# A change to a kernel

A Trainium2 kernel in Tile. Each change is traced through the code before it is run; then its result is given, and at the end why.

## The inputs

From the reference program:

~~~python
D_MODEL = 1024
BATCH = 1
SEQ = 1024
DEPTH = 2
N_HEADS = D_MODEL // 128
QK_NOPE_DIM = 64
QK_ROPE_DIM = 32
QK_HEAD_DIM = QK_NOPE_DIM + QK_ROPE_DIM
V_HEAD_DIM = 64
ATTN_WIDTH = N_HEADS * V_HEAD_DIM
Q_LORA_RANK = D_MODEL // 4
KV_LORA_RANK = D_MODEL // 4
ROPE_THETA = 10000.0
Q_BLOCK = 128
FOURIER_WIDTH = D_MODEL // 2
FOURIER_GROUP_DIM = 128
N_FOURIER_GROUPS = FOURIER_WIDTH // FOURIER_GROUP_DIM
N_BRANCHES = 2
NORM_EPS = 1e-6
IN_WIDTH = (Q_LORA_RANK + KV_LORA_RANK + QK_ROPE_DIM + ATTN_WIDTH
            + 2 * FOURIER_WIDTH + N_BRANCHES * D_MODEL)
DEPTH_2 = 1
D_MIX = D_MODEL
ATT_HEADS = 8
ATT_HEAD_DIM = 64
ATT_WIDTH = ATT_HEADS * ATT_HEAD_DIM
KV_LATENT = 128
IDX_HEADS = 8
IDX_DIM = 32
TOPK_MAX = 256
SSM_WIDTH = D_MIX - ATT_WIDTH
GROUP_CH = 16
N_GROUPS = SSM_WIDTH // GROUP_CH
STATE = 64
DT_MIN = 0.001
DT_MAX = 0.1
LN_EPS = 1e-5
RMS_EPS = 1e-6
DEEPNORM_ALPHA = (2 * DEPTH_2) ** 0.25
DEEPNORM_BETA = (8 * DEPTH_2) ** -0.25
def setup_inputs(seed=0):
    out = dict(first_inputs(seed))
    for name, value in second_inputs(seed + 1).items():
        if name != "x":
            out[name + "_2"] = value
    return out
def setup_inputs(seed=0):
    import zlib
    import numpy as np
    out = dict(_drawn_inputs(seed))
    spreads = {}
    factors = {'norm_g': 4.479,
     'q_latent_g': 8.0,
     'kv_latent_g': 8.0,
     'w_uq': 3.597,
     'w_ukv': 3.25,
     'q_head_g': 8.0,
     'k_head_g': 8.0,
     'w_attn_proj': 3.245,
     'b_merge': 8.0,
     'kv_norm_g_2': 8.0,
     'w_uk_2': 3.288,
     'w_uv_2': 2.678,
     'log_dt_2': 64.0,
     'a_re_2': 64.0,
     'a_im_2': 64.0,
     'b_re_2': 64.0,
     'b_im_2': 64.0,
     'c_re_2': 64.0,
     'c_im_2': 64.0,
     'b_glu_2': 64.0,
     'ln_b_2': 5.699}
    for name, (base, spread) in spreads.items():
        noise = np.random.default_rng([zlib.crc32(name.encode()), seed]).standard_normal(out[name].shape)
        drawn = base * np.exp(spread * noise) if base else spread * noise
        out[name] = __import__('jax').numpy.asarray(drawn.astype(out[name].dtype))
    for name, factor in factors.items():
        out[name] = (out[name] * factor).astype(out[name].dtype)
    return out
~~~

## The kernel

This version passes the check below. Parts that the changes do not touch are left out, as marked.

~~~python
import math
from contextlib import ExitStack
import numpy as np
import concourse.bass as bass
import concourse.tile as tile
from concourse import mybir
from concourse._compat import with_exitstack
from concourse.masks import make_identity
F32 = mybir.dt.float32
F32R = mybir.dt.float32r
I32 = mybir.dt.int32
BF16 = mybir.dt.bfloat16
U16 = mybir.dt.uint16
AF = mybir.ActivationFunctionType
OP = mybir.AluOpType
AX = mybir.AxisListType
S = 1024
D = 1024
NT = 8
H = 8
DK = 96
LAYERS = 2
NSLOT = 44
NMID = 9
TICK = 3.0
S5WAIT = 8
EARLY = 3
DIRECT = 2
PREF = 48
ORDER = (2, 3, 6, 7, 0, 1, 4, 5)
def _round12(a):
    b = np.ascontiguousarray(a, np.float32).view(np.uint32).astype(np.uint64)
    b = ((b + 0x7FF + ((b >> 12) & 1)) >> 12) << 12
    return b.astype(np.uint32).view(np.float32)
C_HI, C_LO, C_CF, C_SF, C_COS, C_SIN, C_ALT, C_END = 0, 2048, 4096, 4224, 4352, 4608, 4864, 5120
def shape_tables():
    t = np.arange(256)
    r = np.arange(256)
    kinds = []
    for fn, odd in ((np.cos, 0), (np.cos, 1), (np.sin, 0), (np.sin, 1)):
        ph = (t[:, None] * (2 * r[None, :] + odd)) % 1024
        kinds.append(fn(2 * np.pi * ph / 1024).astype(np.float32))
    dft = np.stack(kinds).reshape(4, 2, 128, 256).transpose(2, 0, 1, 3).reshape(128, 2048)
    hi = _round12(dft)
    lo = dft - hi
    c = np.arange(128)
    ph = 2 * np.pi * ((c[:, None] * c[None, :]) % 128) / 128
    sc = 1.0 / math.sqrt(S * 128)
    cf = (np.cos(ph) * sc).astype(np.float32)
    sf = (np.sin(ph) * sc).astype(np.float32)
    inv = np.float32(10000.0) ** (-np.arange(16, dtype=np.float32) / np.float32(16))
    ang = np.arange(S, dtype=np.float32)[:, None] * inv[None, :]
    cos = np.cos(ang.astype(np.float64)).astype(np.float32)
    sin = np.sin(ang.astype(np.float64)).astype(np.float32)
    cos2 = np.concatenate([cos, cos], 1).reshape(8, 128, 32).transpose(1, 0, 2).reshape(128, 256)
    sin2 = np.concatenate([-sin, sin], 1).reshape(8, 128, 32).transpose(1, 0, 2).reshape(128, 256)
    alt = np.broadcast_to(np.where(np.arange(256) % 2 == 0, 1.0, -1.0).astype(np.float32), (128, 256))
    return np.ascontiguousarray(np.concatenate([hi, lo, cf, sf, cos2, sin2, alt], 1), np.float32)
class Weights:
    def __init__(self, k):
        self.k = k
        self.chunks = []
        self.loaded = self.cut = self.used = 0
        self.raw = {}
        self.parts = {}
        self.on_act, self.depth = False, 3
    def add(self, *subs):
        self.chunks.append(subs)
    def load(self, upto):
        k = self.k
        while self.loaded < min(upto, len(self.chunks)):
            n = self.loaded
            self.raw[n] = []
            for shape, dmas in self.chunks[n]:
                t = k.s([128] + list(shape), F32, "wraw")
                for dst, src in dmas:
                    k.nc.sync.dma_start(dst(t), src)
                self.raw[n].append(t)
            self.loaded += 1
# ... lines 80 to 95 left out
    def get(self):
        n = self.used
        self.split(n + 1)
        self.load(n + self.depth)
        self.used += 1
        return self.parts.pop(n)
    def ahead(self):
        self.split(self.used + 1)
    def take(self):
        n = self.used
        self.load(n + 1)
        self.used = self.cut = n + 1
        self.load(n + self.depth)
        return self.raw.pop(n)
class Kernel:
    def __init__(self, ctx, tc, a, out):
        self.ctx, self.tc, self.a, self.out = ctx, tc, a, out
        self.nc = tc.nc
        e = ctx.enter_context
        self.cp = e(tc.tile_pool(name="consts", bufs=1))
        self.wp = e(tc.tile_pool(name="work", bufs=1))
        self.pp = e(tc.tile_pool(name="psum", bufs=1, space=bass.MemoryType.PSUM))
        self.dp = e(tc.tile_pool(name="spill", bufs=1, space=bass.MemoryType.DRAM))
        self.n = 0
        self.W = Weights(self)
    def nm(self, name):
        self.n += 1
        return f"{name}_{self.n}"
    def s(self, shape, dt=F32, name="s"):
        return self.wp.tile(shape, dt, tag="s", bufs=NSLOT, name=self.nm(name))
    def m(self, shape, dt=F32, name="m"):
        return self.wp.tile(shape, dt, tag="m", bufs=NMID, name=self.nm(name))
    def sm(self, shape, dt=F32, name="sm"):
        return self.wp.tile(shape, dt, tag="sm", bufs=24, name=self.nm(name))
    def c(self, shape, dt=F32, name="c"):
        return self.cp.tile(shape, dt, name=self.nm(name))
    def A(self, shape, dt=F32):
        return self.pp.tile(shape, dt, tag="A", bufs=2, name=self.nm("pA"))
    def B(self, shape, dt=F32):
        return self.pp.tile(shape, dt, tag="B", bufs=4, name=self.nm("pB"))
    def dram(self, shape, name):
        return self.dp.tile(shape, F32, name=self.nm(name))
# ... lines 138 to 145 left out
        for _ in range(3):
# ... lines 147 to 155 left out
    def split_ps(self, hi, lo, ps):
        self.nc.scalar.activation(hi, ps, AF.Copy)
        self.nc.vector.tensor_tensor(lo, ps, hi.bitcast(F32), op=OP.subtract)
    def mm3(self, ps, terms, first=True, last=True):
        mm = []
        for sh, sl, mh, ml in terms:
            mm += [(sh, mh), (sh, ml), (sl, mh)]
        for i, (st, mv) in enumerate(mm):
            self.nc.tensor.matmul(ps, st, mv, start=first and i == 0, stop=last and i == len(mm) - 1)
    def setup(self):
        nc, a = self.nc, self.a
        self.ident = self.c([128, 128])
        make_identity(nc, self.ident)
        self.identr = self.c([128, 128], F32R)
        nc.vector.tensor_copy(self.identr, self.ident)
        self.hT = None
# ... lines 172 to 183 left out
        at = 0
# ... lines 185 to 217 left out
    def bcast(self, dst, vec, n):
        self.nc.sync.dma_start(dst, bass.AP(tensor=vec.tensor, offset=vec.offset, ap=[[0, 128], [1, n]]))
    def column(self, name, i, n=128):
        j = self.col[name] + i
        return self.cols[:n, j:j + 1]
    def wsub(self, src, k0, nk, c0, nc_):
        ap = src.rearrange("(k p) n -> p k n", p=128)[:, k0:k0 + nk, c0:c0 + nc_]
        return ([nk, nc_], [(lambda t: t, ap)])
    def wsub2(self, src, k0, nk, c0, c1):
        v = src.rearrange("(k p) n -> p k n", p=128)
        return ([nk, 2, 128], [(lambda t, j=j: t[:, :, j, :], v[:, k0:k0 + nk, c:c + 128])
                               for j, c in enumerate((c0, c1))])
# ... lines 230 to 243 left out
        for _ in range(2):
            for c in range(4):
                W.add(self.wsub(a["w_out"][l], 0, 4, 256 * c, 256), self.wsub(a["w_out"][l], 4, 4, 256 * c, 256))
    def act_tiles(self, name):
        return [[[None, None] for _ in range(2)] for _ in range(4)]
    def new_half(self, T, half, name):
        for p in range(4):
            T[p][half] = (self.s([128, 2, 512], F32R, name + "h"), self.s([128, 2, 512], F32R, name + "l"))
    def hT_at(self, T, kt, tok0, n):
        half, o = divmod(tok0, 512)
        hi, lo = T[kt // 2][half]
        return hi[:, kt % 2, o:o + n], lo[:, kt % 2, o:o + n]
    def norm_a(self, l, xs, spread=False):
        nc = self.nc
        ss = self.sm([128, 2])
# ... lines 259 to 282 left out
    def fm(self, T, parts, c0, half):
        ps = self.B([128, 512])
        terms = []
        kt = 0
        for hi, lo in parts:
            for k in range(hi.shape[1]):
                mh, ml = self.hT_at(T, kt, 512 * half, 512)
                terms.append((hi[:, k, c0:c0 + 128], lo[:, k, c0:c0 + 128], mh, ml))
                kt += 1
        self.mm3(ps, terms)
        return ps
    def tm(self, ps, T, parts, tok0, c0=None, n=None):
        terms = []
        kt = 0
        for hi, lo in parts:
            for k in range(hi.shape[1]):
                sh, sl = self.hT_at(T, kt, tok0, 128)
                terms.append((sh, sl, hi[:, k, :], lo[:, k, :]))
                kt += 1
        self.mm3(ps, terms)
    def stage_p1(self, l, T):
# ... lines 304 to 314 left out
        def post(half, cs, ss):
            r = self.rstd(ss, [4, 2], 1.0 / 256, 1e-6)
            cn = []
            for j in range(4):
                c = cs[j]
                for b in range(2):
                    sl = slice(256 * b, 256 * b + 256)
                    nc.vector.scalar_tensor_tensor(c[:, sl], c[:, sl], r[:, j, b:b + 1], latg[:, sl],
                                                   op0=OP.mult, op1=OP.mult)
                cn.append(c)
            return [(2 * half, cn[0:2]), (2 * half + 1, cn[2:4])]
        def trans(pair, cn):
            half, o = pair // 2, 256 * (pair % 2)
            for b, store in ((0, self.cqT), (1, self.ckvT)):
                if pair % 2 == 0:
                    store[half] = self.s([128, 2, 512], F32, "cT")
                ps = self.B([128, 2, 256])
                for k in range(2):
                    for j in range(2):
                        nc.tensor.transpose(ps[:, k, 128 * j:128 * j + 128],
                                            cn[j][:, 256 * b + 128 * k:256 * b + 128 * k + 128], self.ident)
                c = store[half]
                nc.scalar.activation(c[:, :, o:o + 256], ps, AF.Copy)
                if pair % 2 == 1:
                    d = self.dram([128, 1024], "cd")
                    nc.sync.dma_start(d, c.rearrange("p a b -> p (a b)"))
                    store[half] = d
        for half in range(2):
            ss = self.sm([128, 4, 2])
            cs = []
            for j in range(4):
                t = 4 * half + j
                if j % 2 == 0:
                    cpair = self.s([128, 2, 512], F32, "c")
                c = cpair[:, j % 2]
                p1 = self.B([128, 256])
                self.tm(p1, T, wq, 128 * t)
                nc.scalar.activation(c[:, 0:256], p1, AF.Square, accum_out=ss[:, j, 0:1])
                nc.scalar.activation(c[:, 0:256], p1, AF.Copy)
                p2 = self.B([128, 288])
                self.tm(p2, T, wkv, 128 * t)
                nc.scalar.activation(c[:, 256:512], p2[:, 0:256], AF.Square, accum_out=ss[:, j, 1:2])
                nc.scalar.activation(c[:, 256:512], p2[:, 0:256], AF.Copy)
                nc.scalar.activation(self.kpe[:, t, :], p2[:, 256:288], AF.Square, accum_out=ssk[:, t:t + 1])
                nc.scalar.activation(self.kpe[:, t, :], p2[:, 256:288], AF.Copy)
                cs.append(c)
                self.tick()
            if half == 0:
                self.W.ahead()
            for p in pend:
                trans(*p)
            pend = post(half, cs, ss)
            if half == 0:
                for f in self.rest:
                    f()
        self.p1_tail = lambda: [trans(*p) for p in pend]
    def rope_tables(self, l):
        nc, a = self.nc, self.a
        out = {}
        for name, f in (("q_head_g", DK ** -0.5), ("k_head_g", 1.0)):
            g = self.sm([128, 64])
            v = a[name][l]
            for o, lo, n in ((0, 64, 32), (32, 80, 16), (48, 64, 16)):
                self.nc.sync.dma_start(g[:, o:o + n], bass.AP(tensor=v.tensor, offset=v.offset + lo, ap=[[0, 128], [1, n]]))
            t = self.m([128, 2, 8, 32], F32, "rope")
            for j in range(2):
                nc.vector.scalar_tensor_tensor(t[:, j], self.rope[:, j], f,
                                               g[:, None, 32 * j:32 * j + 32].to_broadcast([128, 8, 32]),
                                               op0=OP.mult, op1=OP.mult)
            out[name[0]] = t
        return out
    def stage_fourier(self, l, T):
        nc = self.nc
        tabs = []
        for base in (C_HI, C_LO):
            row = []
            for j in range(2):
                t = self.s([128, 2, 2, 256], F32R, "dft")
                nc.gpsimd.dma_start(t.rearrange("p a b c -> p (a b c)"),
                                    self.a["tables"][:, base + 1024 * j:base + 1024 * j + 1024])
                row.append(t)
            tabs.append(row)
        def tab(part, kind, tt):
            return tabs[part][kind // 2][:, kind % 2, tt, :]
        self.Gd = []
        pend = []
        def dft(g, yh, yl, sp, zs):
            p1 = self.B([128, 512])
            p2 = self.B([128, 512])
            for ps, kinds in ((p1, (0, 1)), (p2, (2, 3))):
                for i, kind in enumerate(kinds):
                    self.mm3(ps[:, 256 * i:256 * i + 256],
                             [(yh[:, tt, kind, :], yl[:, tt, kind, :], tab(0, kind, tt), tab(1, kind, tt))
                              for tt in range(2)])
            p2s = self.m([128, 512], F32, "p2s")
            nc.scalar.activation(p2s[:, 0:256], p2[:, 0:256], AF.Copy)
            nc.vector.scalar_tensor_tensor(p2s[:, 256:512], self.alt, sp[:, 2:3], p2[:, 256:512], op0=OP.mult, op1=OP.add)
            p1e = self.m([128, 256], F32, "p1e")
            nc.vector.scalar_tensor_tensor(p1e, self.alt, sp[:, 0:1], p1[:, 0:256], op0=OP.mult, op1=OP.add)
            f = self.s([128, 1024], F32, "f")
            nc.vector.tensor_tensor(f[:, 0:512:2], p1e, p2s[:, 0:256], op=OP.subtract)
            nc.vector.tensor_tensor(f[:, 1:512:2], p1[:, 256:512], p2s[:, 256:512], op=OP.subtract)
            nc.vector.tensor_tensor(f[:, 1022:512:-2], p1e[:, 1:256], p2s[:, 1:256], op=OP.add)
            nc.vector.tensor_tensor(f[:, 1023:512:-2], p1[:, 256:512], p2s[:, 256:512], op=OP.add)
            nc.vector.tensor_copy(f[:, 512:513], sp[:, 1:2])
            G = self.s([128, 1024], F32, "G")
            nc.vector.tensor_tensor(G, f, zs, op=OP.mult)
            d = self.dram([128, 1024], "Gd")
            nc.sync.dma_start(d, G)
            self.Gd.append(d)
        for g in range(4):
            parts = [(h.rearrange("p k a b -> p k (a b)"), lo.rearrange("p k a b -> p k (a b)")) for h, lo in self.W.get()]
            u = self.s([128, 1024], F32, "u")
            for half in range(2):
                ps = self.fm(T, parts, 0, half)
                nc.scalar.activation(u[:, 512 * half:512 * half + 512], ps, AF.Copy)
                self.tick()
            if g == 0:
                self.p1_tail()
            upm = self.s([128, 2, 512], F32, "upm")
            rev = u[:, 1023:512:-1]
            nc.vector.tensor_tensor(upm[:, 0, 1:512], u[:, 1:512], rev, op=OP.add)
            nc.vector.tensor_tensor(upm[:, 1, 1:512], u[:, 1:512], rev, op=OP.subtract)
            fo = self.s([128, 4, 256], F32, "fold")
            pv, mv = upm[:, 0], upm[:, 1]
            nc.vector.tensor_tensor(fo[:, 0, 0:1], u[:, 0:1], u[:, 512:513], op=OP.add)
            nc.vector.tensor_tensor(fo[:, 1, 0:1], u[:, 0:1], u[:, 512:513], op=OP.subtract)
            nc.vector.memset(fo[:, 2:4, 0:1], 0.0)
            nc.vector.tensor_tensor(fo[:, 0, 1:256], pv[:, 1:256], pv[:, 511:256:-1], op=OP.add)
            nc.vector.tensor_tensor(fo[:, 1, 1:256], pv[:, 1:256], pv[:, 511:256:-1], op=OP.subtract)
            nc.vector.tensor_tensor(fo[:, 2, 1:256], mv[:, 1:256], mv[:, 511:256:-1], op=OP.subtract)
            nc.vector.tensor_tensor(fo[:, 3, 1:256], mv[:, 1:256], mv[:, 511:256:-1], op=OP.add)
            zs = self.s([128, 1024], F32, "zs")
            v = self.sm([128, 3])
            acc = self.sm([128, 1])
            nc.vector.scalar_tensor_tensor(zs[:, 0:256], fo[:, 0, :], 1.0, self.alt, op0=OP.mult, op1=OP.mult, accum_out=acc)
            nc.vector.tensor_copy(v[:, 0:1], pv[:, 256:257])
            nc.vector.tensor_tensor(v[:, 1:2], acc, pv[:, 256:257], op=OP.add)
            nc.vector.tensor_copy(v[:, 2:3], mv[:, 256:257])
            for half in range(2):
                ps = self.fm(T, parts, 128, half)
                z = zs[:, 512 * half:512 * half + 512]
                nc.scalar.activation(z, ps, AF.Sigmoid)
                nc.vector.tensor_tensor(z, ps, z, op=OP.mult)
                if half == 0:
                    if g < 3:
                        self.W.ahead()
                    if pend:
                        dft(*pend.pop())
                self.tick()
            py = self.A([128, 2, 4, 128])
            for tt in range(2):
                for kind in range(4):
                    nc.tensor.matmul(py[:, tt, kind, :], fo[:, kind, 128 * tt:128 * tt + 128],
                                     self.cf[:, 128 * (kind // 2):128 * (kind // 2) + 128], start=True, stop=True)
            px = self.B([128, 4])
            nc.tensor.matmul(px[:, 0:2], self.cf[:, 0:128], v[:, 0:2], start=True, stop=True)
            nc.tensor.matmul(px[:, 2:3], self.cf[:, 128:256], v[:, 2:3], start=True, stop=True)
            sp = self.sm([128, 3])
            nc.scalar.activation(sp, px[:, 0:3], AF.Copy)
            yh = self.s([128, 2, 4, 128], F32R, "yh")
            yl = self.s([128, 2, 4, 128], F32R, "yl")
            self.split_ps(yh, yl, py)
            self.tick()
            pend.append((g, yh, yl, sp, zs))
        self.fourier_tail = lambda: dft(*pend.pop())
    def combos(self, T):
        nc = self.nc
        self.X = {"00": [T[p][0] for p in (0, 1)], "10": [T[p][0] for p in (2, 3)], "11": [T[p][1] for p in (2, 3)],
                  "t1": [], "t2": [], "t3": [], "t4": []}
        sub, add = OP.subtract, OP.add
        def f(x):
            return x.bitcast(F32)
        def split(name, x):
            hi, lo = self.s([128, 2, 512], F32R, "xh"), self.s([128, 2, 512], F32R, "xl")
            nc.scalar.activation(hi, x, AF.Copy)
            nc.vector.tensor_tensor(lo, x, f(hi), op=sub)
            self.X[name].append((hi, lo))
        def tile():
            return self.s([128, 2, 512], F32, "xt")
        for p in range(2):
            (ah, al), (bh, bl) = T[p]
            (ch, cl), (dh, dl) = T[p + 2]
            v, g = nc.vector, nc.gpsimd
            t1, e = tile(), tile()
            v.tensor_tensor(t1, f(bh), f(ah), op=sub)
            g.tensor_tensor(e, f(bl), f(al), op=sub)
            yield
            v.tensor_tensor(t1, t1, e, op=add)
            split("t1", t1)
            yield
            t3, e = tile(), tile()
            v.tensor_tensor(t3, f(dh), f(bh), op=sub)
            g.tensor_tensor(e, f(dl), f(bl), op=sub)
            yield
            v.tensor_tensor(t3, t3, e, op=add)
            split("t3", t3)
            yield
            v.tensor_tensor(t1, f(dh), t1, op=sub)
            v.tensor_tensor(t1, t1, f(dl), op=add)
            split("t2", t1)
            yield
            v.tensor_tensor(t1, f(ch), t1, op=sub)
            v.tensor_tensor(t1, t1, f(cl), op=add)
            split("t4", t1)
            yield
    def stage_gates(self, l, T):
        nc = self.nc
        X = self.X
        self.Za, self.Gate = [], []
        sub, add = OP.subtract, OP.add
        def split(x):
            t = self.s([128, 2, 4, 128], F32R, "wp")
            nc.scalar.activation(t[:, 0], x, AF.Copy)
            nc.vector.tensor_tensor(t[:, 1], x, t[:, 0].bitcast(F32), op=sub)
            return t
# ... lines 531 to 545 left out
        def product(ps, w, name, first):
            x = X[name]
            n = 0
            for p in range(2):
                hi, lo = x[p]
                for k in range(2):
                    for a, b in ((0, hi), (0, lo), (1, hi)):
                        nc.tensor.matmul(ps, w[:, a, 2 * p + k, :], b[:, k, :], start=bool(first) and n == 0, stop=n == 11,
                                         skip_group_check=True)
                        n += 1
# ... lines 556 to 560 left out
            def act(j, h, src=None):
                oh = o[j][:, h]
                if i >= 2:
                    nc.scalar.activation(oh, oh if src is None else src, AF.Sigmoid,
                                         bias=self.column("b_merge", 16 * l + 2 * (i - 2) + j))
                elif src is None:
                    sg = self.s(list(oh.shape), F32, "sg")
                    nc.scalar.activation(sg, oh, AF.Sigmoid)
                    nc.gpsimd.tensor_tensor(oh, oh, sg, op=OP.mult)
                else:
                    nc.scalar.activation(oh, src, AF.Sigmoid)
                    nc.vector.tensor_tensor(oh, src, oh, op=OP.mult)
            def done(j):
                d = self.dram([128, 1024], "gd")
                nc.sync.dma_start(d, o[j])
                (self.Za if i < 2 else self.Gate).append(d)
            def put(j, h, bk, u):
                nc.vector.tensor_tensor(o[j][:, h], u, bank[bk], op=add)
# ... lines 579 to 601 left out
        def make(upto):
            while len(made) < min(upto, len(steps)):
                i, n = steps[len(made)]
                if n == 0:
                    gens[i] = weights()
                made.append(next(gens[i]))
        make(2)
        for s, (i, n) in enumerate(steps):
# ... lines 610 to 663 left out
        def fin_kv():
            s2 = self.sm([128, 8, 8])
            nc.gpsimd.tensor_tensor(s2, ssv, self.ssk[:, :, None].to_broadcast([128, 8, 8]), op=OP.add)
            rr = self.rstd(s2, [8, 8], 1.0 / DK, 1e-6, nc.vector)
            for t in range(NT):
                k = self.k[t]
                r = rr[:, t, :, None]
                nc.vector.tensor_tensor(k[:, :, 0:64], k[:, :, 0:64], r.to_broadcast([128, 8, 64]), op=OP.mult)
                nc.vector.tensor_tensor(k[:, :, 64:96], kr[:, t:t + 1, :].to_broadcast([128, 8, 32]),
                                        r.to_broadcast([128, 8, 32]), op=OP.mult)
# ... lines 674 to 686 left out
        def fin_q(half):
            for t in range(4 * half, 4 * half + 4):
                q = self.q[t]
                cq = tabs["q"][:, 0, t:t + 1, :].to_broadcast([128, 8, 32])
                sq_ = tabs["q"][:, 1, t:t + 1, :]
                tm = self.m([128, 8, 32], F32, "qrt")
                p = nc.gpsimd
                p.tensor_tensor(tm[:, :, 0:16], q[:, :, 80:96], sq_[:, :, 0:16].to_broadcast([128, 8, 16]), op=OP.mult)
                p.tensor_tensor(tm[:, :, 16:32], q[:, :, 64:80], sq_[:, :, 16:32].to_broadcast([128, 8, 16]), op=OP.mult)
                p.tensor_tensor(q[:, :, 64:96], q[:, :, 64:96], cq, op=OP.mult)
                p.tensor_tensor(q[:, :, 64:96], q[:, :, 64:96], tm, op=OP.add)
# ... lines 698 to 708 left out
    def stage_attention(self, l):
# ... lines 710 to 713 left out
        def head_t(h, what, half):
            src, g = (self.q, gq) if what == "q" else (self.k, gk)
            if half == 0:
                qk[h, what] = (self.s([96, 1024], F32R, what + "Th"), self.s([96, 1024], F32R, what + "Tl"))
            hi, lo = qk[h, what]
            ps = self.B([128, 512])
            for j in range(4):
                nc.tensor.transpose(ps[:96, 128 * j:128 * j + 128], src[4 * half + j][:, h, :], self.ident)
            sl = slice(512 * half, 512 * half + 512)
            nc.scalar.activation(hi[:, sl], ps[:96, :], AF.Copy, scale=g)
            nc.vector.scalar_tensor_tensor(lo[:, sl], ps[:96, :], g, hi[:, sl].bitcast(F32), op0=OP.mult, op1=OP.subtract)
        vh = {}
        def pair_v(hp):
            ts = [self.s([128, 4, 2, 128], F32R, "vh") for _ in range(2)]
            for t in range(NT):
                src = self.v[t][hp // 2][:, 2 * (hp % 2):2 * (hp % 2) + 2, :]
                dst = ts[t // 4][:, t % 4]
                nc.scalar.activation(dst[:, :, 0:64], src, AF.Copy)
                nc.gpsimd.tensor_tensor(dst[:, :, 64:128], src, dst[:, :, 0:64].bitcast(F32), op=OP.subtract)
            vh[hp] = ts
# ... lines 734 to 750 left out
        def trans(h, qt):
            p = st.pop((h, qt))
            if qt % 2 == 0:
                pt[h, qt // 2] = [(self.s([128, 4, 256], F32R, "pth"), self.s([128, 4, 256], F32R, "ptl")) for _ in range(2)]
            o = 128 * (qt % 2)
            for j in range(2):
                ps = self.B([128, 4, 128])
                for i in range(4):
                    kt = 4 * j + i
                    nc.tensor.transpose(ps[:, i, :], p[:, 128 * kt:128 * kt + 128], self.ident)
                hi, lo = pt[h, qt // 2][j]
                self.split_ps(hi[:, :, o:o + 128], lo[:, :, o:o + 128], ps)
# ... lines 763 to 776 left out
        def pair_end(hp):
            rec = self.sm([128, 8, 2])
            nc.vector.reciprocal(rec, self.rs[hp])
            wide = self.s([128, 8, 2, 64], F32, "wide")
            nc.gpsimd.tensor_copy(wide, rec[:, :, :, None].to_broadcast([128, 8, 2, 64]))
            za = self.s([128, 1024], F32, "za")
            nc.sync.dma_start(za, self.Za[hp])
            return lambda: pair_fin(hp, wide, za)
# ... lines 785 to 807 left out
        for i in range(len(steps) + 4):
# ... lines 809 to 832 left out
            if ends and (i >= ends[0][0] or i == len(steps) + 3):
                ends.pop(0)[1]()
    def load_split(self, d, name, pool=False):
        r = self.s([128, 1024], F32, name)
        self.nc.sync.dma_start(r, d)
        return self.split_sb(r, name, pool)
    def split_sb(self, r, name, pool=False):
        hi = self.s([128, 1024], F32R, name + "h")
        lo = self.s([128, 1024], F32R, name + "l")
        if pool:
            self.nc.gpsimd.tensor_copy(hi, r)
        else:
            self.nc.scalar.activation(hi, r, AF.Copy)
        (self.nc.gpsimd if pool else self.nc.vector).tensor_tensor(lo, r, hi.bitcast(F32), op=OP.subtract)
        return hi, lo
    def stage_merge(self, l):
        nc = self.nc
        G = self.G
        O = [self.load_split(d, "O") for d in self.Oz[:3]]
        O.append(self.split_sb(self.Oz[3], "O"))
        M = self.act_tiles("m")
# ... lines 854 to 899 left out
                            d = self.dram([128, 1024], "xd")
                            nc.sync.dma_start(d, xs[jj])
                            xd.append(d)
                        pend.append(nxt(t // 2, xs[j - 1:j + 1]))
                    if half == 1 and c == 0 and j < 2:
                        pend.pop(0)()
        self.x_src = xd
        self.rest = pend
    def gain_row(self, l):
        self.ng = self.s([128, 1024], F32, "ng")
        self.bcast(self.ng, self.a["norm_g"][l], 1024)
    def first(self):
        T = self.act_tiles("h")
        self.setup()
        self.x_src = [self.a["x"][0][128 * t:128 * t + 128, :] for t in range(NT)]
        xs = []
        for t in range(NT):
            x = self.s([128, 1024], F32, "x")
            self.nc.sync.dma_start(x, self.x_src[t])
            xs.append(x)
            if t == 1:
                self.gain_row(0)
            if t == 4:
                self.W.load(1)
        self.W.load(2)
        self.W.on_act = True
        norm = [self.norm_a(0, xs[2 * pair:2 * pair + 2], True) for pair in range(2)]
        self.to_features(T, 0, norm[0], "h")
        self.W.split(1)
        self.to_features(T, 1, norm[1], "h")
        norm += [self.norm_a(0, xs[2 * pair:2 * pair + 2], True) for pair in range(2, 4)]
        self.rest = [lambda pair=pair: self.to_features(T, pair, norm[pair], "h") for pair in range(2, 4)]
        self.W.split(2)
        self.W.on_act = False
        self.setup_rest()
        return T
    def layer(self, l, T, last):
        self.side = self.s5_prep() if l == 0 else None
        self.stage_p1(l, T)
        if l == 1:
            self.side = self.s5_more()
        self.stage_fourier(l, T)
        while self.side is not None:
            self.tick()
        for _ in self.combos(T):
            pass
        self.stage_gates(l, T)
        self.stage_qkv(l)
        self.stage_attention(l)
        M = self.stage_merge(l)
        T2 = self.act_tiles("h")
        if not last:
            self.gain_row(l + 1)
        def nxt(pair, xs):
            hs = list(xs) if last else self.norm_a(l + 1, xs)
            return lambda: self.to_features(T2, pair, hs, "h")
        self.stage_out(l, M, nxt)
        return T2
    def block2_weights(self):
        W, a = self.W, self.a
        w = a["w_in_2"][0]
        W.add(*[self.wsub(w, k, 2, 512, 424) for k in (0, 2, 4, 6)])
        for c0 in (1448, 1704, 0, 256, 936, 1192, 1960, 2216):
            W.add(self.wsub(w, 0, 4, c0, 256), self.wsub(w, 4, 4, c0, 256))
        for i in range(4):
            W.add(self.wsub2(a["w_glu_2"][0], 0, 4, 128 * i, 512 + 128 * i))
        for c in range(4):
            W.add(self.wsub(a["w_out_2"][0], 0, 4, 256 * c, 256), self.wsub(a["w_out_2"][0], 4, 4, 256 * c, 256))
    def exact_exp(self, eng, x, n):
        nc = self.nc
        xc, t, r, q, m, y = (self.sm([128, n]) for _ in range(6))
        big = 12582912.0
        eng.tensor_scalar(xc, x, -87.0, 88.0, op0=OP.max, op1=OP.min)
        eng.tensor_scalar(t, xc, 1.4426950408889634, big, op0=OP.mult, op1=OP.add)
        eng.tensor_scalar(t, t, -big, None, op0=OP.add)
        eng.scalar_tensor_tensor(r, t, -0.693359375, xc, op0=OP.mult, op1=OP.add)
        eng.scalar_tensor_tensor(r, t, 2.12194440e-4, r, op0=OP.mult, op1=OP.add)
        eng.tensor_scalar(q, r, 1.0 / 5040, None, op0=OP.mult)
        yield
        for c in (1.0 / 720, 1.0 / 120, 1.0 / 24, 1.0 / 6, 0.5, 1.0):
            eng.scalar_tensor_tensor(q, q, c, r, op0=OP.add, op1=OP.mult)
        eng.tensor_scalar(m.bitcast(I32), t, 127.0, 8388608.0, op0=OP.add, op1=OP.mult)
        eng.scalar_tensor_tensor(y, q, 1.0, m, op0=OP.add, op1=OP.mult)
        eng.tensor_scalar(m, x, -87.0, None, op0=OP.is_ge)
        eng.tensor_tensor(y, y, m, op=OP.mult)
        yield
        return y
    def cmul(self, eng, or_, oi, ar, ai, br, bi, t1, t2):
        eng.tensor_tensor(t1, ar, br, op=OP.mult)
        eng.tensor_tensor(t2, ai, bi, op=OP.mult)
        eng.tensor_tensor(or_, t1, t2, op=OP.subtract)
        eng.tensor_tensor(t1, ar, bi, op=OP.mult)
        eng.tensor_tensor(t2, ai, br, op=OP.mult)
        eng.tensor_tensor(oi, t1, t2, op=OP.add)
    def s5_params(self):
# ... lines 995 to 1015 left out
        L = self.sm([128, 3, 16], F32, "L")
        nc.scalar.activation(L, ps, AF.Copy)
        BC = self.s([128, 2, 2, 16, 16], F32, "BC")
        BB, C = BC[:, 0], BC[:, 1]
# ... lines 1020 to 1048 left out
        P = self.m([128, 2, 16, 9], F32, "P")
# ... lines 1050 to 1105 left out
    def s5_quarter(self, Q, eng):
# ... lines 1107 to 1111 left out
        def wide(x, axis):
            return (x[:, :, None, :] if axis == 2 else x[:, :, :, None]).to_broadcast(sh)
        CA = self.s([128, 2, 4, 8, 16], F32, "CA")
# ... lines 1115 to 1117 left out
        V = self.s([128, 2, 4, 8, 16], F32, "VW")
        self.cmul(eng, V[:, 0], V[:, 1], wide(BB[:, 0, gs], 2), wide(BB[:, 1, gs], 2),
                  wide(P[:, 0, gs, 7::-1], 3), wide(P[:, 1, gs, 7::-1], 3), tmp[:, 0], tmp[:, 1])
        E = self.s([128, 2, 4, 128], F32, "E")
# ... lines 1122 to 1134 left out
        def pe():
            vt = self.s([128, 2, 4, 128], F32, "Vt")
            for i in range(2):
                ps = self.B([128, 4, 128])
                for g in range(4):
                    nc.tensor.transpose(ps[:, g, :], V[:, i, g].rearrange("p s c -> p (s c)"), self.ident)
                nc.scalar.activation(vt[:, i], ps, AF.Copy)
            nc.sync.dma_start(self.s5Vd[Q], vt.rearrange("p a b c -> p (a b c)"))
            K = self.s([32, 4, 15, 16], F32, "K")
            nc.gpsimd.memset(K[:, :, 0:7, :], 0.0)
            ps = self.B([32, 4, 8, 16])
            for g in range(4):
                for r, rhs in ((slice(0, 1), lambda i: C[:, i, 4 * Q + g, :]),
                               (slice(1, 8), lambda i: CA[:, i, g, 0:7, :].rearrange("p t c -> p (t c)"))):
                    for i in range(2):
                        nc.tensor.matmul(ps[:, g, r, :].rearrange("p t c -> p (t c)"),
                                         Bd[:, i, 4 * Q + g].rearrange("p b c -> p (b c)"), rhs(i), start=i == 0, stop=i == 1)
            nc.scalar.activation(K[:, :, 7:15, :], ps, AF.Copy)
            nc.sync.dma_start(self.s5Kd[Q].rearrange("(a b) c t d -> (b c) a (t d)", b=2),
                              K.rearrange("p a t d -> p a (t d)"))
        return pe
    def s5_prep(self):
        nc = self.nc
        yield from self.s5_params()
        yield from self.s5_quarters(0, 2)
        P, _, Bd, C = self.s5
        self.s5_kept = []
        for t, n in ((P, 288), (self.s5_bc, 1024), (Bd, 1024)):
            d = self.dram([128, n], "s5p")
            nc.sync.dma_start(d, self.flat(t))
            self.s5_kept.append(d)
    def s5_more(self):
        nc = self.nc
        P = self.m([128, 2, 16, 9], F32, "P")
        BC = self.s([128, 2, 2, 16, 16], F32, "BC")
        Bd = self.s([128, 2, 16, 2, 16], F32, "Bd")
        for t, d in zip((P, BC, Bd), self.s5_kept):
            nc.sync.dma_start(self.flat(t), d)
        self.s5 = (P, BC[:, 0], Bd, BC[:, 1])
        yield
        yield from self.s5_quarters(2, 4)
    def flat(self, t):
        names = "abcde"[:len(t.shape) - 1]
        return t.rearrange("p %s -> p (%s)" % (" ".join(names), " ".join(names)))
    def s5_quarters(self, lo, hi):
        for q in range(lo, hi):
            pe = self.s5_quarter(q, self.nc.gpsimd)
            for _ in range(S5WAIT):
                yield
            pe()
            yield
    def tick(self):
        if self.side is not None and next(self.side, 1) is not None:
            self.side = None
    def stage_index(self, T):
        nc = self.nc
        wp = self.W.get()
        self.W.ahead()
        sc = 32.0 ** -0.5
        self.wi = self.sm([128, 8, 8], F32, "wi")
        craw = self.s([128, 8, 128], F32, "craw")
        ss = self.sm([128, 8])
        self.qiT, kst = [], []
        self.kiT = self.s([96, 1024], F32R, "kiT")
        pend = []
        def post(t, qs, ks):
            ps = self.A([96, 8, 128], F32R)
            for h in range(8):
                nc.tensor.transpose(ps[:, h, :], qs[:, h, :], self.identr)
            if t >= 2:
                q = self.s([96, 8, 128], F32R, "qiT")
                nc.scalar.activation(q, ps.bitcast(F32), AF.Copy)
                self.qiT.append(q)
            kst.append(ks)
            if t % 4 == 3:
                pk = self.B([96, 4, 128], F32R)
                for j in range(4):
                    nc.tensor.transpose(pk[:, j, :], kst[t - 3 + j], self.identr)
                nc.vector.tensor_copy(self.kiT[:, 128 * (t - 3):128 * t + 128], pk.rearrange("p a b -> p (a b)").bitcast(F32))
        for t in range(NT):
            ps = self.B([128, 424])
            self.tm(ps, T, wp, 128 * t)
            nc.scalar.activation(craw[:, t, :], ps[:, 0:128], AF.Square, accum_out=ss[:, t:t + 1])
            nc.scalar.activation(craw[:, t, :], ps[:, 0:128], AF.Copy)
            qs = self.s([128, 8, 96], F32R, "qs")
            pq = ps[:, 128:384].rearrange("p (h d) -> p h d", h=8)
            for o in (0, 32):
                nc.scalar.activation(qs[:, :, o:o + 32], pq, AF.Copy, scale=sc)
            nc.vector.scalar_tensor_tensor(qs[:, :, 64:96], pq, sc, qs[:, :, 0:32].bitcast(F32), op0=OP.mult, op1=OP.subtract)
            ks = self.s([128, 96], F32R, "ks")
            for o in (0, 64):
                nc.scalar.activation(ks[:, o:o + 32], ps[:, 384:416], AF.Copy)
            nc.vector.tensor_tensor(ks[:, 32:64], ps[:, 384:416], ks[:, 0:32].bitcast(F32), op=OP.subtract)
            nc.scalar.activation(self.wi[:, t, :], ps[:, 416:424], AF.Copy, scale=8.0 ** -0.5)
            pend.append((t, qs, ks))
            if len(pend) > 1:
                post(*pend.pop(0))
            if t == 2:
                self.W.ahead()
            if t == 3:
                for f in self.rest:
                    f()
        post(*pend.pop(0))
        r = self.rstd(ss, 8, 1.0 / 128, 1e-6)
        self.cn = craw
        for t in range(NT):
            nc.vector.scalar_tensor_tensor(craw[:, t, :], craw[:, t, :], r[:, t:t + 1], self.kvg, op0=OP.mult, op1=OP.mult)
    @staticmethod
    def chunks(w):
        out, o = [], 0
        while o < w:
            n = min(512, w - o)
            out.append((o, max(n, 256)))
            o += 512
        return out
# ... lines 1250 to 1271 left out
    def topk(self):
# ... lines 1273 to 1292 left out
        def flip(i, j):
            nc.scalar.activation(sc[j], sc[j], AF.Copy, scale=sgn[:, i:i + 1])
            v.tensor_tensor(sc[j][:, ws[i] - 128:ws[i]], sc[j][:, ws[i] - 128:ws[i]], self.cap, op=OP.min)
# ... lines 1296 to 1349 left out
        for i, j in enumerate(js):
# ... lines 1351 to 1359 left out
            yield 2.4 * w / 1024
    def stage_proj2(self, T, i, tick):
            nc = self.nc
            parts = self.W.get()
            kind = i // 2
            for j in range(2):
# ... lines 1366 to 1369 left out
                for half in range(2):
# ... lines 1371 to 1385 left out
                    if j == 0 and half == 0:
                        self.W.ahead()
                    tick()
                for x in (qs if kind == 1 else [o]):
                    d = self.dram([128, 1024], "pd")
                    nc.sync.dma_start(d, x.bitcast(F32) if kind == 1 else x)
                    (self.Ud, self.Qd, self.Ad, self.Sd)[kind].append(d)
    def stage_s5(self, T, tick):
# ... lines 1394 to 1397 left out
        def front(Q):
            st = {}
            for n, d in (("v", self.s5Vd[Q]), ("e", self.s5Ed[Q])):
                st[n] = self.s([128, 1024], F32, "s5" + n)
                nc.sync.dma_start(st[n], d)
            U = st["U"] = self.s([128, 8, 128], F32, "U")
            uv = self.Ud[Q].rearrange("(g c) (s k) -> s c g k", c=16, s=8)
            for s in range(8):
                nc.sync.dma_start(U[16 * s:16 * s + 16], uv[s])
            return st
        def back(st, Q):
            st["c"] = self.s([128, 1024], F32, "s5c")
            nc.sync.dma_start(st["c"], self.s5Cd[Q])
            W = st["W"] = self.s([128, 8, 8, 16], F32, "Wl")
            kv = self.s5Kd[Q].rearrange("g c t d -> c g t d")
            for s in range(8):
                nc.sync.dma_start(W[16 * s:16 * s + 16].rearrange("p g t d -> p g (t d)"),
                                  kv[:, :, 7 - s:15 - s, :].rearrange("c g t d -> c g (t d)"))
        def vgemm(st):
            ps = self.A([128, 2, 4, 128])
            vt = st["v"].rearrange("p (i g m) -> p i g m", i=2, g=4)
            for i in range(2):
                for g in range(4):
                    for b in range(2):
                        nc.tensor.matmul(ps[64 * b:64 * b + 64, i, g, :], vt[:, i, g, 64 * b:64 * b + 64],
                                         st["U"][:, 2 * g + b, :], start=True, stop=True)
            v = self.s([128, 2, 512], F32, "v5")
            nc.scalar.activation(v, ps.rearrange("p i g k -> p i (g k)"), AF.Copy)
            st["vv"] = v
        def scan(st, Q):
# ... lines 1428 to 1445 left out
            X = v.rearrange("p i (g k) -> p i g k", g=4)
# ... lines 1447 to 1452 left out
        def out(st, Q):
            ps = self.A([128, 2, 4, 128])
            ca = st["c"].rearrange("p (i g m) -> p i g m", i=2, g=4)
            for gg in range(4):
                for b in range(2):
                    sl = slice(64 * b, 64 * b + 64)
                    g = 2 * gg + b
                    nc.tensor.matmul(ps[:, b, gg, :], st["W"][:, g].rearrange("p t d -> p (t d)"), st["U"][:, g, :],
                                     start=True, stop=False)
                    for i in range(2):
                        nc.tensor.matmul(ps[:, b, gg, :], ca[sl, i, gg, :], st["X"][sl, i, gg, :], start=False, stop=i == 1)
            y = st["a"].rearrange("p i (g k) -> p (i g) k", k=128)
            nc.scalar.activation(y.rearrange("p (a b) k -> p b a k", b=2), ps, AF.Copy)
# ... lines 1466 to 1471 left out
        def skip(f):
            y, u = self.s([128, 1024], F32, "yl"), self.s([128, 1024], F32, "ul")
            nc.sync.dma_start(u, self.Ud[f])
            nc.sync.dma_start(y, self.Yd[f])
            nc.vector.scalar_tensor_tensor(y, u, self.column("d_skip_2", f), y, op0=OP.mult, op1=OP.add)
            ys.append(y)
            tick()
        def gelu(f):
            y = ys[f]
            nc.scalar.activation(y, y, AF.Gelu_apprx_tanh)
            hi, lo = self.s([128, 1024], F32R, "Yh"), self.s([128, 1024], F32R, "Yl")
            nc.scalar.activation(hi, y, AF.Copy)
            nc.vector.tensor_tensor(lo, y, hi.bitcast(F32), op=OP.subtract)
            Y.append((hi, lo))
            tick()
        sts = {}
        for i in range(8):
            if i == 7:
                self.dsa_prep()
            self.stage_proj2(T, i, tick)
            Q = i - 1
            if 0 <= Q < 4:
# ... lines 1494 to 1507 left out
        for i in range(4):
# ... lines 1509 to 1513 left out
            for half in range(2):
# ... lines 1515 to 1517 left out
                for b in (1, 0):
# ... lines 1519 to 1525 left out
                    if half == 0 and b == 1:
                        self.W.ahead()
                    tick()
                nc.vector.scalar_tensor_tensor(ov[:, :, nat], pss[1], self.column("b_glu_2", i), g, op0=OP.add, op1=OP.mult)
            nc.vector.tensor_tensor(o, o, gs, op=OP.mult)
# ... lines 1531 to 1585 left out
    def stage_dsa(self):
# ... lines 1587 to 1589 left out
        def query(h):
            qs[h] = self.s([128, 1024], F32R, "q")
            nc.gpsimd.dma_start(qs[h], self.Qd[h])
        def score(h, j):
# ... lines 1594 to 1598 left out
            for o, n in self.chunks(w):
                nc.tensor.matmul(ps[:, o:o + n], qs[h][:, c], hi[:, o:o + n], start=True, stop=False)
                nc.tensor.matmul(ps[:, o:o + n], qs[h][rows, c], lo[rows, o:o + n], start=False, stop=True)
            nm = self.sm([128, 1])
            p = self.s([128, w], F32, "p")
# ... lines 1604 to 1696 left out
    def stage_final(self):
# ... lines 1698 to 1700 left out
        M = {k: self.Md[k] if isinstance(self.Md[k], tuple) else self.load_split(self.Md[k], "M") for k in order}
# ... lines 1702 to 1712 left out
        W = []
        def product(t, c):
            ps = self.B([128, 256])
            terms = []
            for k in order:
                wh, wl = W[c][k // 4]
                terms.append((M[k][0][:, 128 * t:128 * t + 128], M[k][1][:, 128 * t:128 * t + 128],
                              wh[:, k % 4, :], wl[:, k % 4, :]))
            self.mm3(ps, terms)
            xc = xs[t][:, 256 * c:256 * c + 256]
            nc.vector.scalar_tensor_tensor(xc, xc, alpha, ps, op0=OP.mult, op1=OP.add, accum_out=sums[t][:, c:c + 1])
# ... lines 1724 to 1753 left out
    def block2(self, T):
# ... lines 1755 to 1760 left out
        debt = [0.0]
        def tick(us=TICK):
            debt[0] += us
            while debt[0] > 0:
                c = next(gen, None)
                if c is None:
                    debt[0] = -1e9
                    break
                debt[0] -= c
        self.stage_s5(T, tick)
        for _ in gen:
            pass
        self.W.on_act, self.W.depth = False, 3
        self.stage_dsa()
        self.stage_final()
    def run(self):
        for l in range(LAYERS):
            self.layer_weights(l)
        self.block2_weights()
        T = self.first()
        for l in range(LAYERS):
            T = self.layer(l, T, l == LAYERS - 1)
        self.block2(T)
@with_exitstack
def hybrid_kernel(ctx: ExitStack, tc: tile.TileContext, args, out):
    k = Kernel(ctx, tc, args, out)
    k.run()
_INS = ["x", "norm_g", "w_in", "q_latent_g", "kv_latent_g", "w_uq", "w_ukv", "q_head_g", "k_head_g", "w_attn_proj",
        "w_fourier_proj", "b_merge", "w_out", "w_in_2", "kv_norm_g_2", "w_uk_2", "w_uv_2", "log_dt_2", "a_re_2", "a_im_2",
        "b_re_2", "b_im_2", "c_re_2", "c_im_2", "d_skip_2", "w_glu_2", "b_glu_2", "w_out_2", "ln_g_2", "ln_b_2"]
def kernel(**inputs):
# ... lines 1792 to 1795 left out
    from concourse.bass_utils import run_bass_kernel_spmd as _run
    nc = _bacc.Bacc("TRN2", target_bir_lowering=False, num_devices=1)
    arrays, args = {}, {}
    for name in _INS + ["tables"]:
        a = shape_tables() if name == "tables" else _np.ascontiguousarray(inputs[name])
        arrays[f"in_{name}_dram"] = a
        args[name] = nc.dram_tensor(f"in_{name}_dram", a.shape, _mybir.dt.from_np(a.dtype), kind="ExternalInput").ap()
    out = nc.dram_tensor("out_0_dram", (1, S, D), _mybir.dt.float32, kind="ExternalOutput").ap()
# ... lines 1804 to 1808 left out
~~~

## The check

Each version is built for the chip and then run in the instruction-level simulator with its race detector on. The run must end, and the outputs must be finite and agree with the reference within bounds. A version can fail by a data race, a semaphore race, a deadlock, NaN or inf, wrong values, a read of memory that it has not written, or a refusal by the build. The simulator fills memory that was never written with NaN and refuses most reads of bytes that still belong to an earlier tile. Tile gives a tile its slot at its first write; tiles of one tag take their slots in the order in which the code first writes them, while other ready work may be reordered; a deadlock over slots is found when the kernel is built.

## Change 1, to the kernel above

~~~diff
--- before.py
+++ after.py
@@ -24,6 +24,7 @@
 NMID = 9
 TICK = 3.0
 S5WAIT = 8
+MIXG = 1
 EARLY = 3
 DIRECT = 2
 PREF = 48
@@ -428,7 +429,7 @@
             for half in range(2):
                 ps = self.fm(T, parts, 0, half)
                 nc.scalar.activation(u[:, 512 * half:512 * half + 512], ps, AF.Copy)
-                self.tick()
+                self.tick(g >= MIXG)
             if g == 0:
                 self.p1_tail()
             upm = self.s([128, 2, 512], F32, "upm")
@@ -461,7 +462,7 @@
                         self.W.ahead()
                     if pend:
                         dft(*pend.pop())
-                self.tick()
+                self.tick(g >= MIXG)
             py = self.A([128, 2, 4, 128])
             for tt in range(2):
                 for kind in range(4):
@@ -475,7 +476,7 @@
             yh = self.s([128, 2, 4, 128], F32R, "yh")
             yl = self.s([128, 2, 4, 128], F32R, "yl")
             self.split_ps(yh, yl, py)
-            self.tick()
+            self.tick(g >= MIXG)
             pend.append((g, yh, yl, sp, zs))
         self.fourier_tail = lambda: dft(*pend.pop())
     def combos(self, T):
@@ -938,10 +939,11 @@
         self.stage_p1(l, T)
         if l == 1:
             self.side = self.s5_more()
+        self.mix = self.combos(T)
         self.stage_fourier(l, T)
         while self.side is not None:
             self.tick()
-        for _ in self.combos(T):
+        for _ in self.mix:
             pass
         self.stage_gates(l, T)
         self.stage_qkv(l)
@@ -1183,7 +1185,9 @@
                 yield
             pe()
             yield
-    def tick(self):
+    def tick(self, mix=False):
+        if mix:
+            next(self.mix, None)
         if self.side is not None and next(self.side, 1) is not None:
             self.side = None
     def stage_index(self, T):
~~~

### Trace

1. The diff, hunk by hunk.
 - `MIXG = 1`: a Python constant.
 - In `stage_fourier`, the u-half, z-half and end-of-group ticks become `self.tick(g >= MIXG)`. Each may now emit a piece of `combos`, which uses tag "s" (44 slots) on Vector, GpSimd and Scalar.
 - In `layer`, `self.mix = self.combos(T)` is created before the Fourier stage and drained after it. Before, it started only after the side generator had ended.
 - `tick(self, mix=False)` calls `next(self.mix, None)` before it advances the side work.

2. Names and generator mechanics. `combos` is a generator, so `self.X` is assigned at the first `next`, in group 1. The printed `stage_fourier` never reads `self.X`; `stage_gates` does, after `for _ in self.mix: pass`. The ticks in `stage_p1` pass no argument, so they never touch `self.mix` before it exists. An exhausted generator gives None through the default, and the later `for` ends at once. This closes.

3. How far does `combos` get? It yields 6 times per `p`, 12 in all. Groups 1, 2 and 3 each give 2 + 2 + 1 = 5 nexts.
 - Group 1: t1/e of p=0, split t1, t3/e, split t3, t2.
 - Group 2: t4 of p=0, then t1/e, split t1, t3/e and split t3 of p=1.
 - Group 3: t2, t4, end.
 All of it is therefore emitted inside the Fourier stage.

4. Is T complete when it is read? The first read comes in group 1. Half 1 of T is produced by `for f in self.rest: f()` in `stage_p1` at half 0, or earlier. `combos` only reads T, as `fm` does. Concurrent reads of T, which lies in SBUF, are harmless here, and Tile tracks the dependencies. The arithmetic of t1 to t4 is the same in the same order: `t2` still follows `split("t1", t1)`, so overwriting t1 is ordered after its readers. Values do not change.

5. Operands. `e` is computed on GpSimd from SBUF tiles, which is legal, and no PSUM tile is touched by `combos`. No new tile shape appears: `[128, 2, 512]` F32 is 4096 bytes in the same tag. SBUF size does not grow, since `NSLOT` stays 44. What remains is slot lifetime.

6. Slots of tag "s" in the new order. Take layer 1, just before group 3 writes `u`. Which tiles already written still have a later reader?
 - T: 4 pairs × 2 halves × (hi, lo) = 16. `fm(T, parts, 0, half)` and `fm(T, parts, 128, half)` of group 3 read every one. That includes T[0][1] and T[1][1], which formerly died in `combos` with Fourier already over.
 - X: after ten nexts, t1, t2, t3, t4 of p=0 give 8, and t1, t3 of p=1 give 4, so 12. Their readers are in `stage_gates`.
 - `t1` of p=1: 1, still needed for t2 and t4.
 - `tabs`: 4, needed by the dft of groups 2 and 3.
 - pend of group 2: `yh`, `yl`, `zs`, so 3.
 - Split weights of group 3, `for h, lo in self.W.get()`: two subs of up to 4096 bytes would cover eight k tiles, so hi and lo give 4. The body of `split` is left out, as is `layer_weights`; the 4 comes from `fm` needing 8 k tiles and `wsub2` filling a slot with nk = 4.
 Subtotal: 16 + 12 + 1 + 4 + 3 + 4 = 40.

7. The side work in layer 1. `s5_more` yields once after its loads, then 9 times per quarter, and starts at the first Fourier tick.
 - Tick 1: loads.
 - Ticks 2 to 9: quarter 2 waiting.
 - Tick 10: its `pe()`.
 - Tick 11: quarter 3 is emitted.
 - Ticks 11 to 18: waits.
 - Tick 19: `pe()`.
 Group 3 owns ticks 16 to 20, so before its `u`, 15 ticks have passed. Still held for that `pe()` are BC (through `C`), `Bd`, `CA` and `V`: 4 slots. The total is 44, with nothing yet counted for prefetch.

8. Prefetch. `get` calls `self.load(n + self.depth)` with depth 3, so the raw tiles of chunks n+1 and n+2 are loaded. Their shapes are in left-out lines, but each chunk has at least one raw tile in tag "s". So at least 46 are held, and probably 48. The first write of `u` would be one more, against `NSLOT = 44`.

9. Can reordered work free a slot before `u` (or before whichever tile of this list is first refused)?
 - T[0][1], T[1][1] and the group 3 weights are last read by the z matmuls of half 1. In tag B (4 bufs) the first writes go u0, u1, z0, p1, p2, z1. u0 and u1 are released only by the activations into `u`, which has no slot. So z1, the sixth, cannot get a bank.
 - `yh`, `yl`: the last read is p2 of the dft, fifth in that order, so blocked the same way. `zs` waits for `f` and `G`, which are later slots.
 - `CA`, `V`, `Bd`, BC: `pe()` needs `vt` and `K`, later slots, and later B banks.
 - X and the raw gate weights: read in `stage_gates`, behind later tiles.
 - `t1`: its last read comes only after `xh`, `xl` of t2 and `xh` of t4, and itself writes `xl` of t4. Those are new "s" tiles, later than `u`.
 No release precedes the slot request, so this is a cycle.

10. Does the same count clear the old order? Without X and t1, step 7 gives 44 − 13 = 31, about 35 with raw tiles. Adding `u`, `upm`, `fo`, `zs`, `f`, `G` stays at or below about 41. The old `combos` then ran with the Fourier weights and the side tiles gone: T 12 + X 16 + t1 + tabs 4 + pend 3 + raw 4 = 40. Both fit in 44, so the method of counting agrees with a passing kernel.

11. Layer 0. There `s5_params` yields an unseen number of times, so the side tiles in group 3 are uncertain. Without them it is 40 plus 4 raw plus `u` = 45, already too many if each raw chunk has two tiles. The deadlock may therefore be met in layer 0; layer 1 does not depend on that.

12. Weighing. Values, names, engines and operands close. The slot demand does not: 16 X tiles now grow while all 16 T tiles, the weights and the S5 tiles must stay. The slot cycle holds on every schedule, and the build finds it before any simulation. The uncertainty is the unseen weight chunk shape and the body of `split`. The forecast is a deadlock over tag "s".

Verdict before the run: it deadlocks (chance of passing: 8 in 100).

### Result

The version deadlocked.

~~~text
DeadlockException: Deadlock detected!
Tile pB_373_1959 (needed by I-1960, InstMatmult from kernel.py::165) is waiting for a slot of tag 'B' of pool 'psum' (bufs=4); all of that tag's slots are held by pB_365_1892, pB_369_1925, pB_370_1931, pB_372_1940.
Tile xl_361_1884 (needed by I-1886, InstTensorTensor from kernel.py::492) is waiting for a slot of tag 's' of pool 'work' (bufs=44); all of that tag's slots are held by BC_129_506, Bd_293_1525, dft_219_1099, dft_220_1101, dft_221_1103, dft_222_1105, hh_158_691, hh_160_693, hh_162_695, hh_164_697, hh_45_167, hh_47_169, hh_49_171, hh_51_173, hl_159_692, hl_161_694, hl_163_696, hl_165_698, hl_46_168, hl_48_170, hl_50_172, hl_52_174, whi_339_1779, whi_341_1783, wlo_340_1780, wlo_342_1784, wraw_324_1667, wraw_325_1669, xh_270_1415, xh_315_1639, xh_322_1663, xh_328_1700, xh_350_1829, xh_360_1883, xl [cut]
If the tiles on a line above must be live at the same time, raise bufs= for their tag or give some of them another tag.
  line 1808, in kernel: with _tile.TileContext(nc, schedule_with_timeline_sim=True) as tc:
~~~

## Trying a fix

Steps 6 and 8 found it: `xl_361` waits among 44 "s" slots that hold `T`, `dft` and the `xh` tiles; the list is cut. `pB_373` queues behind it. A repair must shorten the overlap; `MIXG` does so without undoing it, and a higher `NSLOT` costs 4096 bytes each.

~~~diff
--- before.py
+++ after.py
@@ -25,5 +25,5 @@
 TICK = 3.0
 S5WAIT = 8
-MIXG = 1
+MIXG = 3
 EARLY = 3
 DIRECT = 2
~~~

Only group 3 now advances `combos`, by five steps. Before its `u`, the trace's 40 falls to 27; four S5 and four raw tiles make 35. Mixing adds at most seven tiles by the end, when the weights are freed. The tight place is layer 0, where quarter 1 is emitted at the second tick: about 41 to 44, partly resting on left-out lines. The dft and z matmuls can free tiles ahead of that. Passing is likely. Chance of passing: 84 in 100.

The patched version passed the check.

The run confirms that a shorter overlap clears the deadlock; the patched version was not run on a chip, and no run tested `NSLOT`. "A repair must shorten the overlap" is too strict as a general rule, since the message also names a larger `bufs=` or another tag for some tiles; either is a cure only where SBUF has room for the extra bytes. The tile totals rest partly on left-out lines. The patch cures the fault by lowering slot demand. It gives up the mixing in groups 1 and 2: five pieces stay in the Fourier stage. "Only group 3 now advances `combos`" holds there alone, since `for _ in self.mix` drains the rest.

## Why change 1 failed

The deciding rule is the check's: within a tag, slots are given in the order in which the code first writes the tiles, so a refused tile also holds back every later tile of its tag. A cycle closes when each release needs one of those. Before the change, `combos` began only after the Fourier groups and the side work, so its long-lived X tiles never stood beside group 3's weights and the S5 tiles.

On a chip. The build stops while the instructions are being ordered, so no program exists and nothing reaches a chip.

The trace in hindsight. The forecast was right. Steps 6 and 9 decided it. Step 8, "The first write of `u` would be one more", is false: the refusal comes at `xl_361`, in the tenth `next`, before group 3's `u`. Step 12's "16 X tiles now grow" is the full demand, since nexts 11 and 12 come before group 3's z matmuls; the build stops earlier, with 11 held and the twelfth refused. Step 7's count is for layer 1, but the build stops in layer 0, so layer 1 is not reached. Step 11's doubt is settled: layer 0 deadlocks, with `BC` and `Bd` among the holders. Step 9's line on `CA` and `V` does not hold in layer 0: the holders are printed in name order and no `CA` stands before `dft_219`, nor any `VW`. In `pe()` the transposes and matmuls that read these tiles write "B" tiles and need no "s" slot of their own. Their release did not break the cycle. The weight count of 4 in step 6 rested on the left-out `split`; `whi` and `wlo` confirm it. Step 8's raw tiles per chunk were a guess; `wraw_324` and `wraw_325` fit two. The patched version, with five nexts in the Fourier stage, bears out that the number of early X tiles decides.

To carry over. When a generator that leaves long-lived tiles is interleaved into an earlier stage sharing its slot tag, count the live tiles at each resume, side work and prefetch included. Take the first write that exceeds `bufs` and check whether any release can come before it.
